# Two-layer trunk with gated linear attention, sparse attention and routed expert layers

A Trainium2 kernel in Tile, and a series of changes to it. Each change is traced through the code, then its result is given.

The kernel runs two layers: gated linear attention and then a compressed, selected and windowed attention, each followed by a routed mixture of 16 experts. Weights and activations are split into fp16 high and low parts, and for most products three TensorE matmuls accumulate in one of eight PSUM banks, which ScalarE and VectorE evacuate to SBUF. To keep TensorE busy, follow-up work such as transposes is stored as Python closures: `later` appends to `queue`, `maxima` appends to `lazy`, and `pump(n)` emits every entry that `queue` held at the call and then at most `n` entries of `lazy`. The order in which closures are emitted is the program order from which read and write dependencies are taken, and semaphore waits enforce them where they are needed. Tiles of one tag share `bufs` slots, given out at first write.

## The inputs

The reference program's inputs, by name, type and shape:

~~~text
x: float32 [1, 512, 1024]
gla_w_in: float32 [1, 1024, 3088]
gla_w_gate_up: float32 [1, 16, 512]
gla_b_gate: float32 [1, 512]
gla_norm_g: float32 [1, 256]
gla_w_out: float32 [1, 1024, 1024]
nsa_w_in: float32 [1, 1024, 2608]
nsa_w_cmp_k1: float32 [1, 2048, 256]
nsa_w_cmp_k2: float32 [1, 256, 64]
nsa_w_cmp_v1: float32 [1, 2048, 256]
nsa_w_cmp_v2: float32 [1, 256, 64]
nsa_cmp_pe: float32 [1, 32, 64]
nsa_w_out: float32 [1, 1024, 1024]
moe_w_router: float32 [1024, 16]
moe_b_router: float32 [16]
moe_w_gate: float32 [2, 16, 1024, 256]
moe_w_up: float32 [2, 16, 1024, 256]
moe_w_down: float32 [2, 16, 256, 1024]
ln_g: float32 [2, 2, 1024]
ln_b: float32 [2, 2, 1024]
~~~

## The kernel

This version passes the check below. Parts that the changes do not touch are left out, as marked.

~~~python
import math
from contextlib import ExitStack, contextmanager
import concourse.bass as bass
import concourse.tile as tile
from concourse import mybir
from concourse._compat import with_exitstack
from concourse.masks import make_identity
F32 = mybir.dt.float32
F16 = mybir.dt.float16
BF16 = mybir.dt.bfloat16
I32 = mybir.dt.int32
U8 = mybir.dt.uint8
AF = mybir.ActivationFunctionType
OP = mybir.AluOpType
AX = mybir.AxisListType
P = 128
D = 1024
KT = 8
NT = 4
S = 512
WS = 64.0
IWS = 1.0 / WS
ALPHA = 4 ** 0.25
EPS = 1e-5
NE = 16
CAP = 96
SLOTS = NE * CAP
GTOP = 16.0
NWX = 3
PUMP = 5
NSA_FIRST = (4, 6, 8, 0)
WCH = 2
NB = 12
NST = 3
NHL = 4
HS = 16.0
NEG = -1e30
class Trunk:
    def __init__(self, ctx, tc, a, out):
        self.ctx, self.tc, self.nc, self.a, self.out = ctx, tc, tc.nc, a, out
        pool = lambda name, bufs, **kw: ctx.enter_context(tc.tile_pool(name=name, bufs=bufs, **kw))
        self.cst = pool("cst", 1)
        self.wp = pool("wp", 1)
        self.xp = pool("xp", 1)
        self.ps = pool("ps", 8, space=bass.MemoryType.PSUM)
        self.dr = pool("dr", 1, space=bass.MemoryType.DRAM)
        self.ph, self.big, self.na2 = None, None, 0
        self.wx, self.nwx, self.unit = None, 0, 0
        self.queue, self.lazy = [], []
        self.consts()
    @contextmanager
    def phase(self, name, na2=0):
        old = self.ph, self.big, self.na2
        with self.tc.tile_pool(name=name, bufs=1, reuse_waits="tile") as p:
            self.ph = p
            if na2:
                self.big, self.na2 = p, na2
            yield
        self.ph, self.big, self.na2 = old
    def later(self, *fns):
        self.queue.extend(fns)
    def pump(self, n=None):
        for _ in range(len(self.queue)):
            self.queue.pop(0)()
        n = len(self.lazy) if n is None else min(n, len(self.lazy))
        for _ in range(n):
            self.lazy.pop(0)()
    def drain(self):
        while self.queue or self.lazy:
            self.pump()
    def const(self, shape, dt, name):
        return self.cst.tile(shape, dt, name=name, tag=name)
    def bank(self, dt=F32):
        return self.ps.tile([P, 512] if dt == F32 else [P, 1024], dt, name="bank", tag="bank")
    def xtile(self, name):
        return self.xp.tile([P, D], F32, name=name, tag="x", bufs=5)
    def A2(self, name="A2"):
        return self.big.tile([P, D], F32, name=name, tag="A2", bufs=self.na2)
    def xt_tile(self, name="xt"):
        return self.xp.tile([P, 2, KT, P], F16, name=name, tag="T", bufs=5)
    def tmp(self, shape, dt, tag, bufs=2):
        return self.ph.tile(shape, dt, name=tag, tag=tag, bufs=bufs)
    def consts(self):
        nc, a = self.nc, self.a
        self.identf = self.const([P, P], F32, "identf")
        make_identity(nc, self.identf)
        self.ident = self.const([P, P], F16, "ident")
        nc.vector.tensor_copy(self.ident, self.identf)
        sm = self.const([P, a["small"].shape[1]], F32, "small")
        nc.sync.dma_start(sm, a["small"])
        self.small = {}
        o = 0
        for name, n in SMALL:
            self.small[name] = sm[:, o:o + n]
            o += n
        self.ln = {}
    def bcast(self, name, row, n, pool=None, tag=None):
        t = (pool or self.cst).tile([P, n], F32, name=tag or name, tag=tag or name)
        self.nc.sync.dma_start(t, bass.AP(tensor=row.tensor, offset=row.offset, ap=[[0, P], [1, n]]))
        return t
    def ln_params(self, i):
        r = []
        for n in ("lng", "lnb"):
            row = self.a[n][i:i + 1]
            t = self.ph.tile([P, D], F32, name=n, tag="ln", bufs=2)
            self.nc.sync.dma_start(t, bass.AP(tensor=row.tensor, offset=row.offset, ap=[[0, P], [1, D]]))
            r.append(t)
        return r
    def load_unit(self, src, after=(), wx=None):
        nc, tc = self.nc, self.tc
        i = self.unit
        self.unit += 1
        st = self.wp.tile([P, 2048], F32, name="wst", tag="wst", bufs=NST)
        nc.sync.dma_start(st, src)
        if wx is None:
            wx = self.wx is not None and i % (NHL + self.nwx) >= NHL
        if wx:
            hl = self.wx.tile([P, 2, 2048], F16, name="whx", tag="whx", bufs=self.nwx)
        else:
            hl = self.wp.tile([P, 2, 2048], F16, name="whl", tag="whl", bufs=NHL)
        with ExitStack() as order:
            for ins in after:
                order.enter_context(tc.issue_after(ins.ins))
            for c in range(WCH):
                s = slice(c * 2048 // WCH, (c + 1) * 2048 // WCH)
                nc.scalar.activation(hl[:, 0, s], st[:, s], AF.Copy, scale=WS)
                nc.vector.scalar_tensor_tensor(hl[:, 1, s], st[:, s], WS, hl[:, 0, s], op0=OP.mult, op1=OP.subtract)
        return hl[:, 0], hl[:, 1]
    def split_small(self, src, n, name, scale=WS):
        nc = self.nc
        hl = self.const([P, 2, n], F16, name)
        nc.scalar.activation(hl[:, 0], src, AF.Copy, scale=scale)
        nc.vector.scalar_tensor_tensor(hl[:, 1], src, scale, hl[:, 0], op0=OP.mult, op1=OP.subtract)
        return hl
    def hilo(self, hi, lo, src):
        self.nc.scalar.activation(hi, src, AF.Copy)
        self.nc.vector.tensor_sub(lo, src, hi)
    def mm3(self, out, terms, hi, lo):
        nc = self.nc
        n = len(terms)
        for i, (l, r) in enumerate(terms):
            nc.tensor.matmul(out, hi(l), hi(r), start=(i == 0), stop=False)
            nc.tensor.matmul(out, hi(l), lo(r), start=False, stop=False)
            nc.tensor.matmul(out, lo(l), hi(r), start=False, stop=(i == n - 1))
    def proj_stationary(self, w, c0, xT):
        nc = self.nc
        ps = self.bank()
        for k in range(KT):
            s = slice(k * 256 + c0, k * 256 + c0 + P)
            nc.tensor.matmul(ps, w[0][:, s], xT[0][:, k, :], start=(k == 0), stop=False)
            nc.tensor.matmul(ps, w[0][:, s], xT[1][:, k, :], start=False, stop=False)
            nc.tensor.matmul(ps, w[1][:, s], xT[0][:, k, :], start=False, stop=(k == KT - 1))
        return ps
    def proj_moving(self, out, w, xt):
        nc = self.nc
        for k in range(KT):
            s = slice(k * 256, (k + 1) * 256)
            nc.tensor.matmul(out, xt[0][:, k], w[0][:, s], start=(k == 0), stop=False)
            nc.tensor.matmul(out, xt[0][:, k], w[1][:, s], start=False, stop=False)
            nc.tensor.matmul(out, xt[1][:, k], w[0][:, s], start=False, stop=(k == KT - 1))
    def load_x(self):
        nc, a = self.nc, self.a
        xT = [self.ph.tile([P, KT, S], F16, name=f"xT{i}", tag="xT", bufs=2) for i in range(2)]
        for k in range(0, KT, 2):
            st = self.wp.tile([P, 2048], F32, name="wst", tag="wst", bufs=NST)
            v = st[:, :1024].rearrange("p (k t) -> p k t", k=2)
            nc.sync.dma_start(st[:, :1024], a["xT"][:, k * S:(k + 2) * S])
            self.hilo(xT[0][:, k:k + 2, :], xT[1][:, k:k + 2, :], v)
        return xT
    def load_x_rows(self):
        self.x = []
        for t in range(NT):
            self.x.append(self.xtile(f"x{t}"))
            self.nc.sync.dma_start(self.x[t], self.a["x"][t * P:(t + 1) * P, :])
    def transpose_split(self, src, name):
        nc = self.nc
        xt = self.xt_tile(name)
        for half in range(2):
            ps = self.bank()
            for j in range(4):
                k = half * 4 + j
                nc.tensor.transpose(ps[:, j * P:(j + 1) * P], src[:, k * P:(k + 1) * P], self.identf)
            v = ps.rearrange("p (k t) -> p k t", k=4)
            self.hilo(xt[:, 0, half * 4:half * 4 + 4], xt[:, 1, half * 4:half * 4 + 4], v)
        return [xt[:, 0], xt[:, 1]]
    def rsqrt(self, v, n, name):
        nc = self.nc
        t = self.tmp([P, 3, n], F32, "rsq" + name, 2)
        y, u = t[:, 0], t[:, 1]
        nc.vector.tensor_scalar(u.bitcast(I32), v.bitcast(I32), 1, None, op0=OP.logical_shift_right)
        nc.vector.tensor_scalar(y.bitcast(I32), u.bitcast(I32), -1.0, float(0x5F3759DF), op0=OP.mult, op1=OP.add)
        for _ in range(3):
            nc.vector.scalar_tensor_tensor(u, y, -0.5, y, op0=OP.mult, op1=OP.mult)
            nc.vector.tensor_mul(u, u, v)
            nc.vector.scalar_tensor_tensor(y, u, 1.5, y, op0=OP.add, op1=OP.mult)
        return y
    def ln_stats(self, r, half):
        if half == 0:
            self.bn = self.tmp([P, 2, 6], F32, "bn", 4)
        self.nc.vector.bn_stats(self.bn[:, half], r[:, half * 512:half * 512 + 512])
    def layer_norm(self, r, lng, lnb):
        nc = self.nc
        V = nc.vector
# ... lines 204 to 216 left out
    def out_proj_begin(self, w, lng, lnb):
        self.op = w, lng, lnb
        self.oT, self.xT = [None] * NT, [None] * NT
        self.rs = self.xp.tile([P, NT, NE], F32, name="rs", tag="rs", bufs=2)
    def out_proj(self, t, half):
# ... lines 222 to 232 left out
        if half == 1:
            self.layer_norm(r, lng, lnb)
            self.x[t] = r
            self.later(lambda: self.finish(t))
    def finish(self, t):
        nc = self.nc
        xt = self.xT[t] = self.transpose_split(self.x[t], f"xt{t}")
        o = self.bank()[:, :NE]
        for k in range(KT):
            s = slice(k * NE, (k + 1) * NE)
            nc.tensor.matmul(o, xt[0][:, k], self.wr[:, 0, s], start=(k == 0), stop=False)
            nc.tensor.matmul(o, xt[0][:, k], self.wr[:, 1, s], start=False, stop=False)
            nc.tensor.matmul(o, xt[1][:, k], self.wr[:, 0, s], start=False, stop=(k == KT - 1))
        self.scored = nc.scalar.activation(self.rs[:, t], o, AF.Tanh, scale=0.5 * IWS)
    def gla(self, xT):
        nc, a = self.nc, self.a
        sm = self.small
        W = a["gla_in"]
# ... lines 251 to 272 left out
        B = lambda name: self.big.tile([P, S], F32, name=name, tag="B", bufs=NB)
        c64 = lambda t: t.rearrange("p (c i) -> p c i", i=64)
        pair = lambda t: t.rearrange("p (a b i) -> p a b i", b=2, i=64)
        E, Z = [], []
        for h in range(4):
            z = self.bank()
            nc.tensor.matmul(z, wgu[:, h * P:(h + 1) * P], gl, start=True, stop=True)
            a2 = self.A2("gate")
            E.append((a2[:, :S], a2[:, S:]))
            Z.append(z)
        def gates():
            for h in range(4):
                zb, az = E[h]
                nc.vector.tensor_scalar(zb, Z[h], sm["gbg"][:, h:h + 1], None, op0=OP.add)
                nc.vector.scalar_tensor_tensor(az, zb, -1.0, zb, op0=OP.mult, op1=OP.min)
                nc.scalar.activation(az, az, AF.Exp)
            for h in range(4):
                zb, az = E[h]
                nc.scalar.activation(az, az, AF.Ln, bias=1.0)
                nc.vector.scalar_tensor_tensor(zb, zb, 0.0, az, op0=OP.min, op1=OP.subtract)
                nc.vector.tensor_tensor_scan(az, seg, zb, 0.0, op0=OP.mult, op1=OP.add)
            for h in range(4):
                e, n = E[h]
                nc.scalar.activation(e, n, AF.Exp, scale=1.0 / GTOP)
                nc.scalar.activation(n, n, AF.Exp, scale=-1.0 / GTOP)
                d = self.const([P, 16], F32, f"dec{h}")
                nc.vector.tensor_copy(d[:, 0:8], c64(e)[:, :, 63])
                nc.vector.tensor_mul(d[:, 8:12], d[:, 0:8:2], d[:, 1:8:2])
                dec.append(d)
        q2, k2T, dec, PT = [None] * 4, [None] * 4, [], [None] * 4
        def evac(h, pq, pk):
# ... lines 304 to 320 left out
            def scores():
# ... lines 322 to 337 left out
                nc.scalar.copy(k2T[h], pt)
            self.later(scores)
        wq = [None] * 4
        for h in range(4):
# ... lines 342 to 353 left out
        def vunit(u, tp):
            ps = self.bank()
            for j in range(2):
                self.proj_moving(ps[:, j * 256:(j + 1) * 256], wv[u], xv[tp * 2 + j])
            for j in range(2):
                nc.scalar.activation(v[tp * 2 + j][:, u * 256:(u + 1) * 256],
                                     ps[:, j * 256:(j + 1) * 256], AF.Copy, scale=IWS)
        def runit(u, tp):
            ps = self.bank()
            for j in range(2):
                self.proj_moving(ps[:, j * 256:(j + 1) * 256], wv[4 + u], xv[tp * 2 + j])
            for j in range(2):
                if gr[tp * 2 + j] is None:
                    gr[tp * 2 + j] = self.A2("gr")
                g = gr[tp * 2 + j][:, u * 256:(u + 1) * 256]
                nc.scalar.activation(g, ps[:, j * 256:(j + 1) * 256], AF.Silu, scale=IWS)
                nc.gpsimd.tensor_mul(g, g, ng)
        for u in range(8):
            if u + 2 < 8:
                wv.append(self.load_unit(W[6 + u]))
            for tp in range(2):
                (vunit if u < 4 else runit)(u % 4, tp)
                self.pump()
        return q2, k2T, dec, PT, v, gr
    def gla_out(self, q2, k2T, dec, PT, v, gr):
        nc = self.nc
        st = [None] * 4
        def heads(p):
# ... lines 382 to 385 left out
            for h in range(4):
                hs = slice(h * 256, (h + 1) * 256)
                if h % 2 == 0:
                    pb = self.bank()
                    kb = self.bank() if p < 3 else None
                cs = slice(h % 2 * 256, h % 2 * 256 + 256)
                po = pb[:, cs]
# ... lines 393 to 395 left out
                if p < 3:
# ... lines 397 to 399 left out
                    if p:
                        nc.vector.scalar_tensor_tensor(ns, st[h], dec[h][:, 8 + p:9 + p], pk, op0=OP.mult, op1=OP.add)
                    else:
                        nc.scalar.copy(ns, pk)
                    st[h] = ns
                jk = self.tmp([P, 256], F16, "jk", 2)
                nc.scalar.activation(jk, po, AF.Square, accum_out=ss[:, h:h + 1])
                pos.append(po)
            nc.vector.tensor_scalar(ss, ss, 1.0 / 256, EPS, op0=OP.mult, op1=OP.add)
            y = self.rsqrt(ss, 4, "g")
# ... lines 410 to 425 left out
    def moe_consts(self):
# ... lines 427 to 446 left out
        self.yslots = self.dr.tile([SLOTS, D], F32, name="yslots")
# ... lines 448 to 450 left out
    def route(self):
        nc = self.nc
        T = lambda shape, name, dt=F32: self.tmp(shape, dt, "rt_" + name, 1)
        V = nc.vector
# ... lines 455 to 461 left out
        V.tensor_tensor(mx, b2[:, :, :, 0], b2[:, :, :, 1], op=OP.max)
        V.tensor_tensor(mn, b2[:, :, :, 0], b2[:, :, :, 1], op=OP.min)
        t1, t2, t3 = T([P, 16], "t1"), T([P, 16], "t2"), T([P, 16], "t3")
        V.tensor_tensor(t1, mx[:, :, 0], mx[:, :, 1], op=OP.max)
        V.tensor_tensor(t2, mx[:, :, 0], mx[:, :, 1], op=OP.min)
        V.tensor_tensor(t3, mn[:, :, 0], mn[:, :, 1], op=OP.max)
        V.tensor_tensor(t2, t2, t3, op=OP.max)
        V.tensor_add(t1, t1, t2)
        def first_max(val, rank, n, out, name):
            v3 = val.rearrange("p (t e) -> p t e", t=NT) if len(val.shape) == 2 else val
            m = T([P, NT], "fm" + name)
            V.tensor_reduce(m, v3, axis=AX.X, op=OP.max)
            eq = T([P, NT, n], "fe" + name)
            rk = rank[:, None, :].to_broadcast([P, NT, n])
            V.tensor_tensor(eq, v3, m[:, :, None].to_broadcast([P, NT, n]), op=OP.is_ge)
            V.tensor_mul(eq, eq, rk)
            V.tensor_reduce(m, eq, axis=AX.X, op=OP.max)
            V.tensor_tensor(out, rk, m[:, :, None].to_broadcast([P, NT, n]), op=OP.is_equal)
# ... lines 480 to 484 left out
        mb = T([P, NT, NE], "mb")
        m4 = lambda t: t.rearrange("p t (g e) -> p (t g) e", e=4)
        V.tensor_mul(m4(mb), m4(bi), ing1[:, :, None].to_broadcast([P, 16, 4]))
        V.tensor_add(m4(mb), m4(mb), pen[:, :, None].to_broadcast([P, 16, 4]))
# ... lines 489 to 495 left out
        for t in range(NT):
            for u in range(t + 1):
                nc.tensor.matmul(pp[:, t * NE:(t + 1) * NE], self.before if u == t else self.ones, o16[:, u],
                                 start=(u == 0), stop=(u == t))
        pc = pp[:, NT * NE:(NT + 1) * NE]
# ... lines 501 to 513 left out
        gi = self.tmp([P, 2 * NT], I32, "rt_gi", 2)
        V.tensor_scalar(gi, sl, float(SLOTS - 1), None, op0=OP.min)
        cm = self.tmp([P, 1], F32, "rt_cm", 1)
        V.tensor_reduce(cm, pc, axis=AX.X, op=OP.max)
# ... lines 518 to 541 left out
    def moe(self, layer, xT, lng, lnb, prefetch=None):
# ... lines 543 to 545 left out
        for t in range(NT):
            v = self.tmp([P, 2, D], F16, "xs", NT)
            nc.scalar.activation(v[:, 0], self.x[t], AF.Copy)
            nc.gpsimd.tensor_sub(v[:, 1], self.x[t], v[:, 0])
            xs.append(v)
        W, XH = {}, {}
        def load(e):
            if e < NE:
                after = (self.routed, self.scored) if e == 1 else ()
                W[e] = [self.load_unit(a["moe"][layer, e, i], after) for i in range(3)]
        def dispatch(e):
# ... lines 557 to 582 left out
        for e in range(NE):
            wg, wu, wd = W.pop(e)
            xh, gs = XH.pop(e)
            hp = self.bank()
            for i, w in enumerate((wg, wu)):
# ... lines 588 to 625 left out
    def dense_moe(self, layer, xT, gm, ci):
        nc, tc, a = self.nc, self.tc, self.a
        load = nc.values_load(ci[0:1, 0:1], min_val=0, max_val=2 * S)
        with tc.If(load > CAP):
            nc.vector.tensor_scalar(gm, gm, IWS / HS, None, op0=OP.mult)
            with tc.For_i(0, NE, 1) as e:
# ... lines 632 to 634 left out
                for fb in range(2):
                    ps = []
                    for w in (wg, wu):
                        b = self.bank()
                        for t in range(NT):
                            o = b[:, t * P:(t + 1) * P]
                            for k in range(KT):
# ... lines 642 to 644 left out
                                nc.tensor.matmul(o, w[0][:, s], xT[t][1][:, k], start=False, stop=(k == KT - 1))
                        ps.append(b)
                    sg = self.A2("dsg")
                    nc.scalar.activation(sg[:, :S], ps[0], AF.Silu, scale=IWS)
# ... lines 649 to 661 left out
    def nsa_consts(self):
        nc = self.nc
        T = lambda shape, name, dt=BF16: self.tmp(shape, dt, name, 1)
# ... lines 665 to 669 left out
                                channel_multiplier=1)
        self.cmq = T([P, NT, 4, 32], "cmq")
        nc.gpsimd.memset(self.cmq, 0.0)
        nc.gpsimd.affine_select(self.cmq, self.cmq, pattern=[[P, NT], [0, 4], [-16, 32]], compare_op=OP.is_ge,
                                fill=NEG, base=-31, channel_multiplier=1)
        self.cmt = T([P, NT, 4, P], "cmt")
        nc.gpsimd.memset(self.cmt, 0.0)
        for g in range(4):
            v = self.cmt[g * 32:(g + 1) * 32]
            nc.gpsimd.affine_select(v, v, pattern=[[P, NT], [0, 4], [1, P]], compare_op=OP.is_ge,
                                    fill=NEG, base=-31, channel_multiplier=-16)
    def rope(self, x, c, s, shape):
        nc = self.nc
        t = self.tmp([P, 2, math.prod(shape[1:])], F32, "rope", 2)
        pat = {4: "p (a b d) -> p a b d", 3: "p (a d) -> p a d", 2: "p d -> p d"}[len(shape)]
        kw = {4: dict(a=shape[1], d=8), 3: dict(d=8), 2: {}}[len(shape)]
        u, w = (t[:, i].rearrange(pat, **kw) for i in range(2))
        x1, x2 = x[..., 0:8], x[..., 8:16]
        nc.vector.tensor_mul(u, x2, s)
        nc.vector.tensor_mul(w, x1, s)
        nc.vector.tensor_mul(x1, x1, c)
        nc.vector.tensor_mul(x2, x2, c)
        nc.vector.tensor_sub(x1, x1, u)
        nc.vector.tensor_add(x2, x2, w)
    def k_layout(self, kt, kf):
        nc = self.nc
        nc.scalar.copy(kt[..., 0:64], kf)
        nc.vector.tensor_copy(kt[..., 64:128], kt[..., 0:64])
        nc.vector.tensor_sub(kt[..., 128:192], kf, kt[..., 0:64])
    def nsa(self, first):
        nc, a = self.nc, self.a
        self.nsa_consts()
        base = self.ph
        T = lambda shape, name, dt=F16, bufs=1: self.tmp(shape, dt, name, bufs)
        PT = lambda shape, name, dt=F16: base.tile(shape, dt, name=name, tag=name, bufs=1)
        with self.phase("nsap"):
            n = self.nsa_proj(first, T, PT)
            self.drain()
        with self.phase("nsaa", 2):
            self.out_proj_begin([self.load_unit(a["nsa_out"][u]) for u in range(4)], *self.ln_params(2))
            self.nsa_attn(T, *n)
        return self.xT
    def nsa_proj(self, first, T, PT):
        nc, a = self.nc, self.a
        sm = self.small
        W = a["nsa_in"]
        rc = sm["rc"].rearrange("p (t d) -> p t d", t=NT)
        rs = sm["rs"].rearrange("p (t d) -> p t d", t=NT)
        ngw = self.split_small(sm["ng"], KT * 48, "ngs")
        kcA, kcB, vc = PT([P, P], "kcA"), PT([P, P], "kcB"), PT([P, 129], "vc")
        kA = [PT([P, 4, S], f"kA{b}") for b in range(2)]
        kB = [PT([P, 4, S], f"kB{b}") for b in range(2)]
        V = [[PT([P, 4, 129], f"V{b}{t}") for t in range(NT)] for b in range(2)]
        qA = [PT([P, NT, 4, P], f"qA{g}") for g in range(4)]
        qB = [PT([P, NT, S], f"qB{g}") for g in range(4)]
        gate = PT([P, NT, 16, 3], "gate", F32)
        PE = lambda shape, name, dt=F16: self.ph.tile(shape, dt, name=name, tag="pe", bufs=5)
        pl = {}
        flat = lambda v: v.rearrange("p j h d -> p (j h d)")
        def gates():
            gb = self.bank()
            for t in range(NT):
                o = gb[:, t * 48:(t + 1) * 48]
                for k in range(KT):
                    s = slice(k * 48, (k + 1) * 48)
                    nc.tensor.matmul(o, xt[t][0][:, k], ngw[:, 0, s], start=(k == 0), stop=False)
                    nc.tensor.matmul(o, xt[t][0][:, k], ngw[:, 1, s], start=False, stop=False)
                    nc.tensor.matmul(o, xt[t][1][:, k], ngw[:, 0, s], start=False, stop=(k == KT - 1))
            g1 = gate.rearrange("p t h b -> p (t h b)")
            nc.scalar.activation(g1, gb[:, :NT * 48], AF.Tanh, scale=0.5 * IWS)
            nc.vector.tensor_scalar(g1, g1, 0.5, 0.5, op0=OP.mult, op1=OP.add)
        def evac_c(kind):
            def evac(tp, ps):
                if tp == 0:
                    pl[kind] = PE([P, 2, 8, 130], "pl" + kind)
                cf = PE([P, 8, 2, 64], "cf", F32)
                src = ps.rearrange("p j h d -> p (j h) d")
                nc.scalar.activation(cf[:, :, 0], src, AF.Copy, scale=IWS)
                nc.scalar.activation(cf[:, :, 1], src, AF.Copy, scale=IWS)
                def post(j):
                    pt = self.bank()
                    for g in range(4):
                        nc.tensor.transpose(pt[:, g * P:(g + 1) * P], cf[:, j * 4 + g].rearrange("p a d -> p (a d)"),
                                            self.identf)
                    t = tp * 2 + j
                    for par in range(2):
                        r = slice(par * 64, par * 64 + 64)
                        sv = pt[r].rearrange("p (g c o e) -> p g c o e", g=4, o=8, e=2)[:, :, :, :, par]
                        dv = lambda i: pl[kind][r, i, :, 0:128].rearrange(
                            "p o (g c) -> p g c o", g=4)[:, :, t * 8:t * 8 + 8]
                        for g in range(4):
                            nc.scalar.copy(dv(0)[:, g], sv[:, g])
                            nc.vector.tensor_sub(dv(1)[:, g], sv[:, g], dv(0)[:, g])
                self.later(lambda: post(0), lambda: post(1))
            return evac
        hm = {}
        def compress(kind, b, w):
            p = pl[kind]
            if b == 0:
                pe = sm["pe"].rearrange("p (s o) -> p o s", s=2)
                nc.scalar.copy(p[:, 0, :, 128:130], pe)
                nc.vector.tensor_sub(p[:, 1, :, 128:130], pe, p[:, 0, :, 128:130])
                hm[kind] = T([P, 2, 2, P], "hm" + kind), self.split_small(sm["w2" + kind], 128, "w2" + kind)
            h, w2 = hm[kind]
            o = self.bank()[:, :129]
            for j in range(16):
                ws = slice(j * P, (j + 1) * P)
                rhs = [p[:, i, j % 8, j // 8:j // 8 + 129] for i in range(2)]
                nc.tensor.matmul(o, w[0][:, ws], rhs[0], start=(j == 0), stop=False)
                nc.tensor.matmul(o, w[0][:, ws], rhs[1], start=False, stop=False)
                nc.tensor.matmul(o, w[1][:, ws], rhs[0], start=False, stop=(j == 15))
            bias = T([P, 1], "cb", F32, 2)
            nc.vector.tensor_scalar(bias, o[:, 128:129], IWS, None, op0=OP.mult)
            hx = T([P, 2, P], "hx", F32, 2)
            nc.vector.tensor_scalar(hx[:, 0], o[:, 0:128], IWS, bias, op0=OP.mult, op1=OP.add)
# ... lines 785 to 787 left out
            if b == 1:
                self.later(lambda: compress2(kind))
        def compress2(kind):
            h, w2 = hm[kind]
# ... lines 792 to 808 left out
            nc.vector.memset(kt[:, 196:198], 1.0)
            def post():
                pt = self.bank(F16)
                nc.tensor.transpose(pt[:, 0:128], kt[:, 0:128], self.ident)
                nc.tensor.transpose(pt[:70, 128:256], kt[:, 128:198], self.ident)
                nc.scalar.copy(kcA, pt[:, 0:128])
                nc.scalar.copy(kcB[:70], pt[:70, 128:256])
                maxima(0)
            self.later(post)
        bc = lambda t, tp: t[:, tp * 2:tp * 2 + 2][:, :, None, :].to_broadcast([P, 2, 4, 8])
        def evac_k(b):
            def evac(tp, ps):
                kf = T([P, 2, 4, 64], "kf", F32, 2)
                nc.scalar.activation(flat(kf), flat(ps), AF.Copy, scale=IWS)
                self.rope(kf, bc(rc, tp), bc(rs, tp), [P, 2, 4, 8])
                kt = PE([P, 8, 198], "kt")
                self.k_layout(kt, kf.rearrange("p j h d -> p (j h) d"))
                nc.gpsimd.memset(kt[:, :, 192:198], 0.0)
                nc.gpsimd.memset(kt[:, :, 192 + 2 * b:194 + 2 * b], 1.0)
                def post(i, n):
                    pt = self.bank(F16)
                    for jh in range(8):
                        nc.tensor.transpose(pt[:n, jh * P:(jh + 1) * P], kt[:, jh, i * 128:i * 128 + n], self.ident)
                    dst = (kA, kB)[i][b][:n, :, tp * 256:(tp + 1) * 256].rearrange("p g (j k) -> p g j k", j=2)
                    src = pt[:n].rearrange("p (j g k) -> p g j k", j=2, g=4)
                    if i == 0:
                        nc.scalar.copy(dst, src)
                    else:
                        nc.vector.tensor_copy(dst, src)
                self.later(lambda: post(0, 128), lambda: post(1, 70))
            return evac
        def evac_v(b):
            def evac(tp, ps):
                for j in range(2):
                    v = V[b][tp * 2 + j]
                    nc.scalar.activation(v[:, :, 0:64], ps[:, j], AF.Copy, scale=IWS)
                    nc.vector.scalar_tensor_tensor(v[:, :, 65:129], ps[:, j], IWS, v[:, :, 0:64],
                                                   op0=OP.mult, op1=OP.subtract)
                    nc.gpsimd.memset(v[:, :, 64:65], 1.0)
            return evac
        QT = {}
        def evac_q(g):
            def evac(tp, ps):
                if tp == 0:
                    QT[g] = PE([P, NT, 4, 136], "QT")
                qf = T([P, 2, 4, 64], "kf", F32, 2)
                nc.scalar.activation(flat(qf), flat(ps), AF.Copy, scale=IWS / 8)
                self.rope(qf, bc(rc, tp), bc(rs, tp), [P, 2, 4, 8])
                for j in range(2):
                    qt = QT[g][:, tp * 2 + j]
                    nc.scalar.copy(qt[:, :, 64:128], qf[:, j])
                    nc.vector.tensor_sub(qt[:, :, 0:64], qf[:, j], qt[:, :, 64:128])
                def post():
                    pt = self.bank(F16)
                    for j in range(2):
                        for h in range(4):
                            nc.tensor.transpose(pt[:, (j * 4 + h) * P:(j * 4 + h + 1) * P],
                                                QT[g][:, tp * 2 + j, h, 0:128], self.ident)
                    nc.scalar.copy(flat(qA[g][:, tp * 2:tp * 2 + 2]), pt)
                self.later(post)
                if tp == 1 and g:
                    maxima(g)
            return evac
        def maxima(g):
            mm = T([P, 3, NT, 4], "mm", F32, 2)
            def cmp():
                mc = self.bank()
                nc.tensor.matmul(mc, self.identb, self.cmq.rearrange("p t h c -> p (t h c)"), start=True, stop=False,
                                 skip_group_check=True)
                for t in range(NT):
                    for h in range(4):
                        c = (t * 4 + h) * 32
                        nc.tensor.matmul(mc[:, c:c + 32], qA[g][:, t, h], kcA[:, g * 32:(g + 1) * 32], start=False,
                                         stop=(t == 3 and h == 3), skip_group_check=True)
                m = mm[:, 2].rearrange("p t h -> p (t h)")
                nc.vector.tensor_reduce(m, mc.rearrange("p (a c) -> p a c", c=32), axis=AX.X, op=OP.max)
                nc.vector.tensor_scalar(m, m, -30000.0, None, op0=OP.max)
            def part(t, b, h1):
                n = (t + 1) * P
                hb = (4, 2, 1, 1)[t]
                for h0 in range(h1, h1 + (4, 4, 2, 2)[t], hb):
                    sc = self.bank()
                    for i in range(hb):
                        o = sc[:, i * n:(i + 1) * n]
                        nc.tensor.matmul(o, qA[g][:, t, h0 + i], kA[b][:, g, :n], start=True, stop=False)
                        nc.tensor.matmul(o[:, n - P:], self.identb, self.mq, start=False, stop=True)
                    nc.vector.tensor_reduce(mm[:, b, t, h0:h0 + hb], sc[:, :hb * n].rearrange("p (h n) -> p h n", h=hb),
                                            axis=AX.X, op=OP.max)
            def fin():
                mt = QT[g][:, :, :, 128:134].rearrange("p t h (b e) -> p b t h e", b=3)
                nc.vector.tensor_scalar(mt[:, :, :, :, 0], mm, -1.0, None, op0=OP.mult)
                nc.vector.scalar_tensor_tensor(mt[:, :, :, :, 1], mm, -1.0, mt[:, :, :, :, 0], op0=OP.mult,
                                               op1=OP.subtract)
            def post(tp):
                pt = self.bank(F16)
                for j in range(2):
                    for h in range(4):
                        c = (j * 4 + h) * P
                        nc.tensor.transpose(pt[:70, c:c + P], QT[g][:, tp * 2 + j, h, 64:134], self.ident)
                nc.scalar.copy(qB[g][:70, tp * 2:tp * 2 + 2].rearrange("p t q -> p (t q)"), pt[:70])
            self.lazy.append(cmp)
            for t in range(NT):
                for b in range(2):
                    for h1 in range(0, 4, (4, 4, 2, 2)[t]):
                        self.lazy.append(lambda t=t, b=b, h1=h1: part(t, b, h1))
            self.lazy.extend((fin, lambda: post(0), lambda: post(1)))
        steps = [("c", "k"), ("k", 0), ("k", 1), ("q", 0)]
        evacs = {"c": evac_c, "k": evac_k, "v": evac_v, "q": evac_q}
        def project(kind, arg, w, tp):
            ps = self.bank()
            for j in range(2):
                self.proj_moving(ps[:, j * 256:(j + 1) * 256], w, xt[tp * 2 + j])
            self.pump(PUMP)
            evacs[kind](arg)(tp, ps.rearrange("p (j h d) -> p j h d", j=2, d=64))
        ws = first
        xt = [None] * NT
        for tp in range(2):
            ps = [self.bank() for _ in range(4)]
            for j in range(2):
                t = tp * 2 + j
                xt[t] = self.transpose_split(self.x[t], f"xt{t}")
                for i in range(4):
                    self.proj_moving(ps[i][:, j * 256:(j + 1) * 256], ws[i], xt[t])
                    if j == 0:
                        self.pump(PUMP)
            for i in range(4):
                evacs[steps[i][0]](steps[i][1])(tp, ps[i].rearrange("p (j h d) -> p j h d", j=2, d=64))
        srcs = [a["ck1"][0], a["ck1"][1], W[1], W[2], W[3], W[5], W[7], W[9], a["cv1"][0], a["cv1"][1]]
        run = [("ck", 0), ("ck", 1), ("q", 1), ("q", 2), ("q", 3), ("c", "v"), ("v", 0), ("v", 1), ("cv", 0), ("cv", 1)]
        ws = [self.load_unit(srcs[i]) for i in range(2)]
        gates()
        for i, r in enumerate(run):
            if i + 2 < len(srcs):
                ws.append(self.load_unit(srcs[i + 2]))
            if r[0] in ("ck", "cv"):
                if i == 0:
                    self.pump()
                compress(r[0][1], r[1], ws[i])
                self.pump(PUMP)
            else:
                for tp in range(2):
                    project(r[0], r[1], ws[i], tp)
        return kcA, kcB, vc, kA, kB, V, qA, qB, gate
    def nsa_attn(self, T, kcA, kcB, vc, kA, kB, V, qA, qB, gate):
        nc = self.nc
        cnt = [0]
        qa = lambda g, t: qA[g][:, t].rearrange("p h q -> p (h q)")
        qb = lambda g, t: qB[g][:70, t]
        def split(hi, lo, src, diag):
            i = cnt[0]
            cnt[0] += 1
            if i % 2:
                nc.scalar.activation(hi, src, AF.Copy)
            else:
                nc.vector.tensor_copy(hi, src)
            (nc.gpsimd if not diag and i % 3 == 0 else nc.vector).tensor_sub(lo, src, hi)
        def cmp_scores(t):
            cs = self.bank()
            nc.tensor.matmul(cs, self.identb, self.cmt[:, t].rearrange("p h q -> p (h q)"), start=True, stop=False,
                             skip_group_check=True)
            for g in range(4):
                gs = slice(g * 32, (g + 1) * 32)
                nc.tensor.matmul(cs[gs], kcA[:, gs], qa(g, t), start=False, stop=False, skip_group_check=True,
# ... lines 972 to 979 left out
        def scores(t, g, b):
            ph = self.wp.tile([P, 4, 2, S], F16, name="ph", tag="wst", bufs=NST)
# ... lines 982 to 994 left out
        def pv(t, g, b, ph):
            ob = self.bank()
            for h in range(4):
                hs = slice(h * P, (h + 1) * P)
                o0 = ob[:, h * 65:(h + 1) * 65]
                for j in range(t + 1):
                    nc.tensor.matmul(o0, ph[:, j, 0, hs], V[b][j][:, g, 0:65], start=(j == 0), stop=False)
                    nc.tensor.matmul(o0[:, :64], ph[:, j, 0, hs], V[b][j][:, g, 65:129], start=False, stop=False)
                    nc.tensor.matmul(o0, ph[:, j, 1, hs], V[b][j][:, g, 0:65], start=False, stop=(j == t))
            return ob
# ... lines 1005 to 1015 left out
        def combine(t, g, i, ob, o):
# ... lines 1017 to 1023 left out
            if i == 0:
                nc.vector.tensor_mul(og, v, cb)
            else:
                tt = T([P, 4, 64], "ott", F32, 2)
                nc.vector.tensor_mul(tt, v, cb)
# ... lines 1029 to 1031 left out
        def begin(i):
            if i < len(order):
                t, g, b = order[i]
                if g == 0 and b == 0:
                    pch[t] = cmp_scores(t)
                    o[t] = self.A2("o")
                ph[i] = scores(t, g, b)
        fill = []
        begin(0)
        for i, (t, g, b) in enumerate(order):
            begin(i + 1)
            if b == 0:
                combine(t, g, 0, cmp_pv(g, pch[t]), o[t])
            combine(t, g, 1 + b, pv(t, g, b, ph.pop(i)), o[t])
            self.pump()
            if fill and i % 2:
                fill.pop(0)()
            if g == 3 and b == 1:
                def tr(t=t):
                    self.oT[t] = self.transpose_split(o[t], f"oT{t}")
                fill += [tr, lambda t=t: self.out_proj(t, 0), lambda t=t: self.out_proj(t, 1)]
        for f in fill:
            f()
            self.pump()
        self.drain()
SMALL = [("gl", 128), ("gbg", 4), ("wr", 128), ("ng", 384), ("w2k", 128), ("w2v", 128), ("pe", 16),
         ("rc", 32), ("rs", 32), ("cc", 8), ("cs", 8)]
@with_exitstack
def trunk_kernel(ctx: ExitStack, tc: tile.TileContext, a, out, stage=99):
# ... lines 1061 to 1064 left out
    for layer in range(2):
        if layer == 0:
            with m.phase("gla", 8):
                with m.phase("glap"):
                    g = m.gla(m.load_x())
                with m.phase("glao"):
                    m.out_proj_begin([m.load_unit(a["gla_out"][u]) for u in range(4)], *m.ln_params(0))
                    m.gla_out(*g)
        else:
            if stage < 2:
                break
            with m.phase("nsa"):
                m.nsa(first)
        if stage >= 2 * layer + 1:
            with m.phase(f"moe{layer}", 6), tc.tile_pool(name=f"wx{layer}", bufs=1, reuse_waits="tile") as wx:
                m.wx, m.nwx = wx, NWX
                def prefetch():
                    first.extend(m.load_unit(a["nsa_in"][u], wx=False) for u in NSA_FIRST)
                first = []
                m.moe(layer, m.xT, *m.ln_params(2 * layer + 1), prefetch=None if layer else prefetch)
                m.wx = None
    for t in range(NT):
        nc.sync.dma_start(out[t * P:(t + 1) * P, :], m.x[t])
def layout(inputs):
    import numpy as np
    f = {k: np.ascontiguousarray(np.asarray(v)) for k, v in inputs.items()}
    def units(w):
        n = w.shape[1] // 256
        return np.ascontiguousarray(w.reshape(KT, P, n, 256).transpose(2, 1, 0, 3).reshape(n, P, 2048))
    def rows(w):
        return np.ascontiguousarray(w.reshape(-1, P, w.shape[1]).transpose(1, 0, 2).reshape(P, -1))
# ... lines 1096 to 1102 left out
    ce = np.tile(np.append(np.arange(31) * 16 + 31, 0), 4).astype(np.float32)
    cang = ce[:, None] * inv[None, :]
    tk = lambda t: t.reshape(NT, P, half).transpose(1, 0, 2).reshape(P, NT * half)
    pe = f["nsa_cmp_pe"][0]
    parts = {
# ... lines 1108 to 1112 left out
    small = np.concatenate([np.asarray(parts[n], np.float32) for n, _ in SMALL], axis=1)
    c1 = lambda w: np.ascontiguousarray(w.reshape(16, P, 2, P).transpose(2, 1, 0, 3).reshape(2, P, 2048))
    wg, wu, wd = f["moe_w_gate"], f["moe_w_up"], f["moe_w_down"]
    gu = lambda w: w.reshape(2, NE, KT, P, 256).transpose(0, 1, 3, 2, 4).reshape(2, NE, P, 2048)
    dn = wd.reshape(2, NE, 2, P, D).transpose(0, 1, 3, 2, 4).reshape(2, NE, P, 2048)
    arrays = {
# ... lines 1119 to 1127 left out
def kernel(**inputs):
    import concourse.bacc as _bacc
    from concourse.bass_utils import run_bass_kernel_spmd as _run
    nc = _bacc.Bacc("TRN2", target_bir_lowering=False, num_devices=1)
    arrays = layout(inputs)
    aps = {n: nc.dram_tensor(n, v.shape, mybir.dt.from_np(v.dtype), kind="ExternalInput").ap() for n, v in arrays.items()}
    out = nc.dram_tensor("out", (S, D), F32, kind="ExternalOutput").ap()
    with tile.TileContext(nc) as tc:
        trunk_kernel(tc, aps, out)
    r = _run(nc, [arrays], core_ids=[0])
    return r.results[0]["out"].reshape(1, S, D)
~~~

## The check

Each version is built for the chip and then run in the instruction-level simulator with its race detector on. The run must end, and the outputs must be finite and agree with the reference within bounds. A version can fail by a data race (a PSUM bank conflict among them), a semaphore race, a deadlock, NaN or inf, wrong values, a read of memory that it has not written, or a refusal by the build. The simulator fills memory that was never written with NaN and refuses most reads of bytes that still belong to an earlier tile. Tile gives a tile its slot at its first write; tiles of one tag take their slots in the order in which the code first writes them, while other ready work may be reordered; a deadlock over slots is found when the kernel is built.

## Change 1, to the kernel above

~~~diff
--- before.py
+++ after.py
@@ -46,7 +46,7 @@
         self.dr = pool("dr", 1, space=bass.MemoryType.DRAM)
         self.ph, self.big, self.na2 = None, None, 0
         self.wx, self.nwx, self.unit = None, 0, 0
-        self.queue, self.lazy = [], []
+        self.queue = []
         self.consts()
     @contextmanager
     def phase(self, name, na2=0):
@@ -60,13 +60,11 @@
     def later(self, *fns):
         self.queue.extend(fns)
     def pump(self, n=None):
-        for _ in range(len(self.queue)):
+        n = len(self.queue) if n is None else min(n, len(self.queue))
+        for _ in range(n):
             self.queue.pop(0)()
-        n = len(self.lazy) if n is None else min(n, len(self.lazy))
-        for _ in range(n):
-            self.lazy.pop(0)()
     def drain(self):
-        while self.queue or self.lazy:
+        while self.queue:
             self.pump()
     def const(self, shape, dt, name):
         return self.cst.tile(shape, dt, name=name, tag=name)
@@ -906,12 +904,12 @@
                         c = (j * 4 + h) * P
                         nc.tensor.transpose(pt[:70, c:c + P], QT[g][:, tp * 2 + j, h, 64:134], self.ident)
                 nc.scalar.copy(qB[g][:70, tp * 2:tp * 2 + 2].rearrange("p t q -> p (t q)"), pt[:70])
-            self.lazy.append(cmp)
+            self.later(cmp)
             for t in range(NT):
                 for b in range(2):
                     for h1 in range(0, 4, (4, 4, 2, 2)[t]):
-                        self.lazy.append(lambda t=t, b=b, h1=h1: part(t, b, h1))
-            self.lazy.extend((fin, lambda: post(0), lambda: post(1)))
+                        self.later(lambda t=t, b=b, h1=h1: part(t, b, h1))
+            self.later(fin, lambda: post(0), lambda: post(1))
         steps = [("c", "k"), ("k", 0), ("k", 1), ("q", 0)]
         evacs = {"c": evac_c, "k": evac_k, "v": evac_v, "q": evac_q}
         def project(kind, arg, w, tp):
~~~

The change removes the `lazy` list, puts the pieces of `maxima` into the one `queue`, and makes `pump(n)` run at most `n` entries of that queue. Two things are to be checked: whether every `post` of `evac_c("v")` has written its part of `pl["v"]` before `compress` reads it, and whether each tile of tag "pe" has its last reader early enough for later tiles to get its slot.

`evac_c("v")` appends four `post` calls. Each `maxima(g)` appends `cmp`, 12 `part` calls, `fin` and two `post` calls, 16 entries, and `evac_q` adds two for each of groups 1 to 3. So 4 × 16 + 6 = 70 entries stand ahead, and the four are entries 71 to 74. `maxima(0)` is appended inside the pump of the first `project` call. Eleven `project` calls remain before `("cv", 0)`, and 11 × 5 = 55 entries run. In `nsa_proj` the full `self.pump()` stands under `if i == 0:` only, so `compress("v", 0)` starts with 19 entries waiting, the four `post` calls last.

`compress` itself writes only columns 128:130 of `pl["v"]`, its first write. The matmuls then read `j // 8:j // 8 + 129`, so columns 0:128 hold what an earlier tile of tag "pe", such as a finished `QT`, left.

For the slots, the last readers of `QT[0]`, `QT[1]` and `QT[2]` are entries 16, 34 and 52, all emitted. `QT[3]`, two `cf` tiles and `pl["v"]` need four of five slots. The slots suffice, but the contents of `pl["v"]` are missing.

Verdict: it reads memory that it has not written, or goes out of bounds.

Result: the version read memory that it had not written, or went out of bounds.

~~~text
RuntimeError: Attempt to read data for sbuf tensor plv_8566 (id: 533) accessed memory that's potentially conflicting with
  - QT_7877 (line 724, id: 509)
~~~

## Change 2, to the kernel above

~~~diff
--- before.py
+++ after.py
@@ -906,12 +906,12 @@
                         c = (j * 4 + h) * P
                         nc.tensor.transpose(pt[:70, c:c + P], QT[g][:, tp * 2 + j, h, 64:134], self.ident)
                 nc.scalar.copy(qB[g][:70, tp * 2:tp * 2 + 2].rearrange("p t q -> p (t q)"), pt[:70])
-            self.lazy.append(cmp)
+            self.later(cmp)
             for t in range(NT):
                 for b in range(2):
                     for h1 in range(0, 4, (4, 4, 2, 2)[t]):
-                        self.lazy.append(lambda t=t, b=b, h1=h1: part(t, b, h1))
-            self.lazy.extend((fin, lambda: post(0), lambda: post(1)))
+                        self.later(lambda t=t, b=b, h1=h1: part(t, b, h1))
+            self.later(fin, lambda: post(0), lambda: post(1))
         steps = [("c", "k"), ("k", 0), ("k", 1), ("q", 0)]
         evacs = {"c": evac_c, "k": evac_k, "v": evac_v, "q": evac_q}
         def project(kind, arg, w, tp):
~~~

The change queues all pieces of `maxima` with `later` instead of on `lazy`, so one `pump` emits them all rather than at most `PUMP`. Two things are to be checked: whether the eight "bank" slots suffice while those pieces come between the matmuls into `ps` in `project` and its evacuation, and whether `qA[g]`, `kcA` and `QT[g]` are written before the pieces of `maxima(g)` that read them.

`project` takes one bank for `ps`, issues its matmuls and then calls `self.pump(PUMP)`, which now emits up to 17 entries: one `post` of `evac_q` and the 16 of one `maxima`. Their `self.bank()` calls number 1 in `cmp`, 2, 4, 8 and 8 in `part` for `t` from 0 to 3, 2 in the `post` calls of `maxima` and 1 in that of `evac_q`, 26 in all. Each of these banks is filled and read out within its own entry, and no entry touches `ps`. With `ps` holding one slot of eight, the other seven are freed by instructions that precede the next first write, so no circle forms.

`kcA` is written in the `post` of `compress2` before that closure calls `maxima(0)`. Both `post` calls for `qA[0]` have run by the `self.pump()` under `if i == 0:`. For groups 1 to 3, `self.later(post)` precedes `maxima(g)`, and `self.queue.pop(0)` takes the oldest first. `evac_q` writes columns 0:128 of `QT[g]` directly; `fin` writes 128:134 and is queued ahead of both readers. Every read follows its write.

Verdict: it passes the check.

Result: the version passed the check.

## Change 3, to the kernel above

~~~diff
--- before.py
+++ after.py
@@ -906,7 +906,7 @@
                         c = (j * 4 + h) * P
                         nc.tensor.transpose(pt[:70, c:c + P], QT[g][:, tp * 2 + j, h, 64:134], self.ident)
                 nc.scalar.copy(qB[g][:70, tp * 2:tp * 2 + 2].rearrange("p t q -> p (t q)"), pt[:70])
-            self.lazy.append(cmp)
+            self.later(cmp)
             for t in range(NT):
                 for b in range(2):
                     for h1 in range(0, 4, (4, 4, 2, 2)[t]):
~~~

The change puts `cmp` of `maxima` on `queue` with `later`, while the `part` calls, `fin` and the two `post` calls stay on `lazy`. Two things are to be checked: whether `cmp` writes `mm[:, 2]` before `fin` reads it for every `g`, `maxima(0)` called inside `pump` included, and whether the two buffers of tag "mm" are free when a later `cmp` first writes its tile.

`maxima(0)` is called by the `post` of `compress2`, inside the queue loop of the first `project` call's pump. `range(len(self.queue))` was fixed at 1, so `cmp` waits for the second pump, while the first goes on to five `part` calls. `fin` is the 13th of 15 lazy entries; at five per pump it falls in the third. For groups 1 to 3, `maxima(g)` is called from `evac_q`, outside a pump, and the next pump empties `queue` before it touches `lazy`. `cmp` therefore writes `mm[:, 2]` before `fin` reads it for all four groups.

Number the twelve `project` calls 1 to 12. The lazy entries of the four groups fill pumps 1 to 3, 4 to 6, 7 to 9 and 10 to 12, with `fin` in pumps 3, 6, 9 and 12. `cmp` of groups 1, 2 and 3 first writes its `mm` at the head of pumps 3, 5 and 7. The live pairs are then groups 0 and 1, 1 and 2, 2 and 3, since `fin` of group 0 precedes pump 5 and that of group 1 precedes pump 7. Two buffers cover every first write.

Verdict: it passes the check.

Result: the version passed the check.
